# A change to a kernel

A Trainium2 kernel in raw Bass. Each change is traced through the code before it is run; then its result is given, and at the end why.

## The inputs

From the reference program:

~~~python
D_MODEL = 1024
BATCH = 1
SEQ = 1024
DEPTH = 1
ATT_HEADS = 8
ATT_HEAD_DIM = 64
ATT_WIDTH = ATT_HEADS * ATT_HEAD_DIM
Q_BLOCK = 128
CONV_WIDTH = 512
CONV_TAPS = 31
SC_WIDTH = 512
SC_TAPS = 3
N_BRANCH = 3
_IN_SIZES = (ATT_WIDTH, ATT_WIDTH, ATT_WIDTH, ATT_HEADS,
             CONV_WIDTH, CONV_WIDTH, SC_WIDTH, SC_WIDTH, SC_WIDTH)
IN_COLS = sum(_IN_SIZES)
IN_SPLITS = [sum(_IN_SIZES[:i + 1]) for i in range(len(_IN_SIZES) - 1)]
N_EXPERTS = 32
N_GROUPS = 8
EXPERTS_PER_GROUP = N_EXPERTS // N_GROUPS
TOP_K = 2
EXPERT_FF = 512
DISPATCH_BLOCK = 256
DEEPNORM_ALPHA = (2 * DEPTH) ** 0.25
DEEPNORM_BETA = (8 * DEPTH) ** -0.25
LN_EPS = 1e-5
kernel_name = "fox_conformer_shortconv_grouped_moe_deepnorm"
_drawn_inputs = setup_inputs
def setup_inputs(seed: int = 0) -> dict:
    key = jax.random.key(seed)
    ks = jax.random.split(key, 24)
    f32 = jnp.float32
    L, D = DEPTH, D_MODEL
    nrm = lambda k, shape: jax.random.normal(k, shape, f32)
    x = nrm(ks[0], (BATCH, SEQ, D))
    w_in = nrm(ks[1], (L, D, IN_COLS)) * D ** -0.5
    b_forget = 3.0 + 0.1 * nrm(ks[2], (L, ATT_HEADS))
    conv_w = nrm(ks[3], (L, CONV_TAPS, CONV_WIDTH)) * CONV_TAPS ** -0.5
    conv_b = 0.02 * nrm(ks[4], (L, CONV_WIDTH))
    conv_ln_g = 1.0 + 0.02 * nrm(ks[5], (L, CONV_WIDTH))
    conv_ln_b = 0.02 * nrm(ks[6], (L, CONV_WIDTH))
    sc_w = nrm(ks[7], (L, SC_TAPS, SC_WIDTH)) * SC_TAPS ** -0.5
    w_branch = nrm(ks[8], (L, N_BRANCH, ATT_WIDTH, D)) * (ATT_WIDTH ** -0.5 * DEEPNORM_BETA)
    w_gate = nrm(ks[9], (L, N_BRANCH, D, D)) * D ** -0.5
    b_gate = 0.02 * nrm(ks[10], (L, N_BRANCH, D))
    w_out = nrm(ks[11], (L, D, D)) * (D ** -0.5 * DEEPNORM_BETA)
    ln1_g = 1.0 + 0.02 * nrm(ks[12], (L, D))
    ln1_b = 0.02 * nrm(ks[13], (L, D))
    w_up = nrm(ks[14], (L, N_EXPERTS, D, 2 * EXPERT_FF)) * D ** -0.5
    w_down = nrm(ks[15], (L, N_EXPERTS, EXPERT_FF, D)) * (EXPERT_FF ** -0.5 * DEEPNORM_BETA)
    ln2_g = 1.0 + 0.02 * nrm(ks[16], (L, D))
    ln2_b = 0.02 * nrm(ks[17], (L, D))
    w_router = nrm(ks[18], (D, N_EXPERTS)) * D ** -0.5
    b_router = 0.01 * nrm(ks[19], (N_EXPERTS,))
    return {"x": x, "w_in": w_in, "b_forget": b_forget, "conv_w": conv_w,
            "conv_b": conv_b, "conv_ln_g": conv_ln_g, "conv_ln_b": conv_ln_b,
            "sc_w": sc_w, "w_branch": w_branch, "w_gate": w_gate, "b_gate": b_gate,
            "w_out": w_out, "ln1_g": ln1_g, "ln1_b": ln1_b, "w_up": w_up,
            "w_down": w_down, "ln2_g": ln2_g, "ln2_b": ln2_b,
            "w_router": w_router, "b_router": b_router}
def setup_inputs(seed=0):
    import zlib
    import numpy as np
    out = dict(_drawn_inputs(seed))
    spreads = {}
    factors = {'b_forget': 34.808,
     'conv_b': 3.859,
     'conv_ln_g': 4.329,
     'conv_ln_b': 7.729,
     'b_gate': 5.446,
     'ln2_g': 8.203,
     'ln2_b': 8.23}
    for name, (base, spread) in spreads.items():
        noise = np.random.default_rng([zlib.crc32(name.encode()), seed]).standard_normal(out[name].shape)
        drawn = base * np.exp(spread * noise) if base else spread * noise
        out[name] = __import__('jax').numpy.asarray(drawn.astype(out[name].dtype))
    for name, factor in factors.items():
        out[name] = (out[name] * factor).astype(out[name].dtype)
    return out
~~~

## The kernel

This version passes the check below. Parts that the changes do not touch are left out, as marked.

~~~python
import numpy as np
import concourse.bass as bass
from concourse import mybir
from contextlib import ExitStack
FP32 = mybir.dt.float32
FP32R = mybir.dt.float32r
BF16 = mybir.dt.bfloat16
I32 = mybir.dt.int32
ALU = mybir.AluOpType
ACT = mybir.ActivationFunctionType
AX = mybir.AxisListType
P = 128
SEQ = 1024
D = 1024
KT = D // P
TT = SEQ // P
HALF = 512
HEADS, DH = 8, 64
W = 512
CT = W // P
CTAPS, STAPS = 31, 3
NBR = 3
Q0, K0, V0, F0 = 0, W, 2 * W, 3 * W
A0 = F0 + HEADS
G0, B0, C0, H0 = A0 + W, A0 + 2 * W, A0 + 3 * W, A0 + 4 * W
KC = 4
RING = 4
FLO = 32
ROW_CONVW = 0
ROW_SCW = CTAPS
ROW_CONVB = ROW_SCW + STAPS
ROW_LNG = ROW_CONVB + 1
ROW_LNB = ROW_LNG + 1
ROW_BGATE = ROW_LNB + 1
ROWS = ROW_BGATE + NBR * D // W
NE, NG, EPG, TOPK = 32, 8, 4, 2
FF = 512
NBLK = NE + (SEQ * TOPK) // P
NB1 = NBLK + 1
NO_TOK = 4 * SEQ
UPT, DNT = D // P, FF // P
XT = UPT + DNT
RSPL = 6
RING_KB = (80, 88, 96, 104, 144, 152, 160, 168, 176, 116, 192, 132, 124, 184, 64)
GRP = 2
NOV = NB1 - NE
RRAW = len(RING_KB)
STATIC = NE - 1
O_PIECE = 8
ALPHA = 2.0 ** 0.25
EPS = 1e-5
MASKED = -1e30
KB = 1024
PASSES = 3
SUMS0, ADDS0 = 12, 8
LN_D = 5
PAIRS = []
for _r in range(CT):
    PAIRS += [("h", "c", _r), ("b", "q", _r)] + ([("a", "g", _r + 1)] if _r + 1 < CT else []) + [("k", "v", _r)]
# ... lines 60 to 66 stand in the diff
CC = CB + 2 * GT
STEPS = HEADS * TT
ORDER = (7, 0, 6, 1, 5, 2, 4, 3)
PAIRED = {2: 0, 3: 1, 6: 2, 7: 3}
AUG = DH + 4
STREAM = [("g", 0, 0), ("g", 0, 1), ("g", 1, 0), ("g", 1, 1), ("b", 0, 0)]
for _i in range(2, KT):
    STREAM += [("g", _i, 0), ("g", _i, 1), ("b", _i - 1, 0)]
STREAM += [("b", _t, 0) for _t in range(KT - 1, NBR * KT)]
CE = CC + len(STREAM)
POS = {_w: CC + _p for _p, _w in enumerate(STREAM)}
POSTS = dict(h=1 + STAPS, b=1, a=1, k=0)
POST = [1 + sum(POSTS[_p[0]] for _p in PAIRS[:_s + 1]) for _s in range(NP)]
TAPS_AFTER = dict(h=(0, 0, 2, 1, 2, 1, 1), b=(0, 2, 2, 1, 2, 1, 1), a=(1, 2, 1, 1, 2, 1, 1), k=(1, 2, 2, 1, 2, 1, 1))
TAPS = [(0, 1, 2, 1, 1, 0, 0), (0, 0, 1, 1, 2, 1, 1)] + [TAPS_AFTER[PAIRS[_s - 1][0]] for _s in range(2, NP)]
CONV_STORE = {4: 0, 8: 1, 12: 2}
BANKS = (0, 1, 2, 3, 6, 7)
ADDS = ("u2", "u4", "c11", "u3", "c22", "c12", "c21")
DONE_BY = (None, "c22", "u2", "c11", "u3", "c12", "c21")
ACT_OUT = [1 + sum(_p[1] in "gq" for _p in PAIRS[:_s + 1]) for _s in range(NP)]
def program(nc, x, w_in, b_forget, conv_w, conv_b, conv_ln_g, conv_ln_b, sc_w,
            w_branch, w_gate, b_gate, w_out, ln1_g, ln1_b, w_up, w_down,
            ln2_g, ln2_b, w_router, b_router, out):
    ctx = ExitStack()
    base = (nc.sbuf_base + 127) // 128 * 128
    def at(name, shape, dtype, kb):
        return nc.alloc_sbuf_tensor_at(name, shape, dtype, offset=base + int(kb * KB))
    def sem(name):
        return ctx.enter_context(nc.semaphore(name))
    with ctx:
        ctx.enter_context(nc.sbuf_tensor("whole_map", [P, 207 * KB // 4], FP32))
        xt_hi = at("xt_hi", [P, KT, SEQ], FP32R, 0)
        xt_lo = at("xt_lo", [P, KT, SEQ], FP32R, 32)
        x_raw = at("x_raw", [P, TT, D], FP32, 96)
        ts = at("ts", [P, 4, 2, KC, HALF], FP32R, 64)
        x_sum = at("x_sum", [P, 4, KT, P], FP32, 128)
        t_raw = [[at(f"t_raw{m}{j}", [P, KC, P], FP32, kb + 2 * j) for j in range(2)]
                 for m, kb in enumerate((168, 194.75, 180.5, 184.75))]
        qs = [at("qs0", [P, SEQ], FP32, 132), at("qs1", [P, SEQ], FP32, 136)]
        cst = at("cst", [P, SEQ], FP32, 140)
        w_far = at("w_far", [P, KC, P], FP32, 188.75)
        w_s1 = at("w_s1", [P, KC, P], FP32, 190.75)
        w_s2 = at("w_s2", [P, KC, P], FP32, 192.75)
        p1s = at("p1s", [P, HALF], FP32, 194.75)
        u23 = at("u23", [P, HALF], FP32, 196.75)
        u4s = at("u4s", [P, HALF], FP32, 198.75)
        conv = at("conv", [P, CT, SEQ], FP32, 112)
        sc1 = at("sc1", [P, SEQ], FP32, 128)
        q_raw = at("q_raw", [P, SEQ], FP32, 64)
        k_raw = at("k_raw", [P, SEQ], FP32, 68)
        vt_raw = at("vt_raw", [P, SEQ], FP32, 72)
        wf_raw = at("wf_raw", [P, KT, HEADS], FP32, 176.5)
        wf_two = at("wf_two", [P, KT, FLO + HEADS], FP32R, 202.75)
        w_raw = at("w_raw", [P, RING, KC, P], FP32, 144)
        w_hi = at("w_hi", [P, RING, KC, P], FP32R, 152)
        w_lo = at("w_lo", [P, RING, KC, P], FP32R, 160)
        upad = [at("upad0", [P, CTAPS - 1 + SEQ], FP32, 168), at("upad1", [P, CTAPS - 1 + SEQ], FP32, 172.25)]
        sg = at("sg", [P, SEQ], FP32, 176.5)
        hpad = at("hpad", [P, STAPS - 1 + SEQ], FP32, 180.5)
        cbuf = at("cbuf", [P, SEQ], FP32, 184.75)
        scacc = at("scacc", [P, SEQ], FP32, 184.75)
        rows = at("rows", [ROWS, W], FP32, 200.75)
        fz = at("fz", [HEADS, SEQ], FP32, 128)
        fe = at("fe", [HEADS, SEQ], FP32, 132)
        fc = at("fc", [HEADS, SEQ], FP32, 136)
        f_hi = at("f_hi", [HEADS, SEQ], FP32R, 128)
        f_lo = at("f_lo", [HEADS, SEQ], FP32R, 140)
        o_att = at("o_att", [P, CT, SEQ], FP32, 188)
        gate_t = [at("gate_t0", [P, SEQ], FP32, 76), at("gate_t1", [P, SEQ], FP32, 140)]
        q_dup = [at("q_dup0", [P, SEQ], FP32R, 80), at("q_dup1", [P, SEQ], FP32R, 96)]
        k_two = [at("k_two0", [P, SEQ], FP32R, 84), at("k_two1", [P, SEQ], FP32R, 100)]
        q_low = [at("q_low0", [AUG, SEQ], FP32R, 88), at("q_low1", [AUG, SEQ], FP32R, 104)]
        k_aug = [at("k_aug0", [AUG, SEQ], FP32R, 92), at("k_aug1", [AUG, SEQ], FP32R, 108)]
        v_two = at("v_two", [P, TT, 4, DH], FP32R, 132)
        pt_hi = [at("pt_hi0", [P, TT, 2 * P], FP32R, 112), at("pt_hi1", [P, KC, 2 * P], FP32R, 177)]
        pt_lo = [at("pt_lo0", [P, TT, 2 * P], FP32R, 120), at("pt_lo1", [P, KC, 2 * P], FP32R, 181)]
        prob = [at("prob0", [P, SEQ], FP32, 173), at("prob1", [P, HALF], FP32, 128)]
        o_half = at("o_half", [P, 2, 2 * P], FP32, 130)
        ident = at("ident", [P, P], FP32, 204)
        ident_b = at("ident_b", [P, P], BF16, 204.5)
# ... lines 147 to 333 left out
        def chunk(s, j):
            return FIRST + s * UNITS + j
# ... lines 336 to 339 left out
        def by_pool(c):
            return FIRST <= c < CB and (c - FIRST) % UNITS not in LO_DVE
        def wait_lo(e, c):
            if by_pool(c):
                e.wait_ge(lo_pool, sum(by_pool(i) for i in range(c + 1)))
            else:
                e.wait_ge(lo_ok, sum(not by_pool(i) for i in range(min(c + 1, CB))) + max(c + 1 - CB, 0))
        def whole(c):
            if c < FIRST:
# ... lines 349 to 351 left out
            s, j = (c - FIRST) // UNITS, (c - FIRST) % UNITS
            return (w_raw[:, 0], w_s1[:], w_s2[:], w_raw[:, 2], w_raw[:, 1], w_s1[:], w_raw[:, 3] if s % 2 == 0 else w_far[:])[j]
        def raw_loads(c):
            return 1 if c < FIRST else 1 + NP + (c - CB) // RING + 1
# ... lines 356 to 360 left out
        def _(sp):
            def load_x(t):
                sp.dma_start(x_raw[:, t, :], x[0, t * P:(t + 1) * P, :]).then_inc(tile_in[t], 16)
            def raw(c):
                if c < FIRST:
# ... lines 366 to 590 left out
        def _(pool):
# ... lines 592 to 635 left out
            def split_w(c):
                if by_pool(c):
                    pool.wait_ge(hi_ok, c + 1)
                    nc.gpsimd.tensor_tensor(w_lo[:, c % RING], whole(c), w_hi[:, c % RING], ALU.subtract).then_inc(lo_pool, 1)
# ... lines 640 to 658 left out
            for c in range(FIRST, FIRST + 3):
                split_w(c)
# ... lines 661 to 663 left out
            for s in range(NP):
                for j in range(UNITS):
                    if chunk(s, j + 3) < CB:
                        split_w(chunk(s, j + 3))
# ... lines 668 to 787 left out
        def _(pe):
# ... lines 789 to 853 left out
            for c in range(FIRST):
# ... lines 855 to 1184 left out
        def _(act):
# ... lines 1186 to 1191 left out
            def split_w(c):
                if FIRST <= c < CB:
                    s, j = (c - FIRST) // UNITS, (c - FIRST) % UNITS
                    if j in (0, 3, 6):
                        act.wait_ge(raw_in[(0, 2, 3)[j // 3]], 16 * (s + 2))
                    else:
                        act.wait_ge(w_sum, SUMS0 + 4 * s + {1: 1, 2: 2, 4: 3, 5: 4}[j])
                else:
                    act.wait_ge(raw_in[c % RING], 16 * raw_loads(c))
                act.wait_ge(w_used, c + 1)
                nc.scalar.activation(w_hi[:, c % RING], whole(c), ACT.Copy).then_inc(hi_ok, 1)
# ... lines 1203 to 1252 left out
            split_w(0)
            split_w(1)
            split_x_in(4)
            split_x_in(5)
            split_w(2)
            split_x_in(6)
            split_w(3)
# ... lines 1260 to 1267 left out
            for c in range(FIRST, FIRST + 3):
                split_w(c)
            for s in range(NP):
                for j in range(UNITS):
                    if j == 1:
                        keep(s)
                    if chunk(s, j + 3) < CB + 2:
                        split_w(chunk(s, j + 3))
# ... lines 1276 to 1317 left out
            for n in range(STEPS + 2):
# ... lines 1319 to 1331 left out
                if n < STEPS and q < 2:
                    split_w(CB + 2 * (m + 1) + q)
# ... lines 1334 to 1349 left out
            split_w(CC + 2)
            split_w(CC + 3)
            split_w(CC + 4)
            gate(0)
            split_w(CC + 5)
# ... lines 1355 to 1359 left out
            for p, (kind, j, half) in enumerate(STREAM):
# ... lines 1361 to 1364 left out
                if CC + p + 4 < CE:
                    split_w(CC + p + 4)
# ... lines 1367 to 1512 left out
        def _(dve):
# ... lines 1514 to 1546 left out
            def split_w(c):
                dve.wait_ge(hi_ok, c + 1)
                nc.vector.tensor_tensor(w_lo[:, c % RING], whole(c), w_hi[:, c % RING], ALU.subtract).then_inc(lo_ok, 1)
# ... lines 1550 to 1556 left out
                nc.vector.tensor_tensor(t_raw[1][u % 2][:], b[:, KC:KT], t_raw[0][u % 2][:], ALU.subtract).then_inc(c_add, 1)
            def split_t(u):
                for m in range(4):
                    dve.wait_ge(xt_h, TT + 4 * u + m + 1)
                    cut = (slice(None), slice(u * P, (u + 1) * P))
                    nc.vector.tensor_tensor(ts[:, m, 1, :, cut[1]], t_raw[m][u % 2][:], ts[:, m, 0, :, cut[1]], ALU.subtract).then_inc(xt_l, 1)
            def add(s, name):
                one, two, i = PAIRS[s]
                j, held, dst = {"u2": (2, p1s[:], u23[:]), "u4": (1, u23[:], u4s[:]), "c11": (3, p1s[:], dest(s, 0)[:, 0:HALF]),
                                "u3": (4, u23[:], u23[:]), "c22": (1, u23[:], dest(s, 1)[:, HALF:SEQ]),
                                "c12": (5, u4s[:], dest(s, 0)[:, HALF:SEQ]), "c21": (6, u23[:], dest(s, 1)[:, 0:HALF])}[name]
                dve.wait_ge(w_used, RING + chunk(s, j) + 1)
                if name == "u2":
                    dve.wait_ge(p1_ok, s + 1)
                    if s:
                        dve.wait_ge(c_add, added(s - 1, "c21"))
                elif name in ("u4", "u3", "c22"):
                    dve.wait_ge(c_add, added(s, {"u4": "u2", "u3": "u4", "c22": "u3"}[name]))
                kind = one if name in ("c11", "c12") else two if name in ("c22", "c21") else ""
                if kind in ("b", "q"):
                    dve.wait_ge(forget_out, 128)
                    dve.wait_ge(*((sc_out, 16 * i) if kind == "b" else (qkv_out, 48 * i)))
                elif kind in ("k", "v"):
                    dve.wait_ge(qkv_out, 48 * i + (16 if kind == "v" else 0))
                nc.vector.tensor_tensor(dst, ps[:, bank_of(s, j), :], held, ALU.add).then_inc(c_add, 1)
            def finish(s, part, link):
                one, two, i = PAIRS[s]
                if one == "a" and part == 2:
                    dve.wait_ge(act_out, ACT_OUT[s])
                    link(nc.vector.tensor_tensor(dest(s, 0), dest(s, 0), sg[:], ALU.mult))
                elif one in "bh" and part == 0:
                    dve.wait_ge(c_add, added(s, "c21"))
                    link(nc.vector.tensor_tensor(dest(s, 0), dest(s, 0), (scacc if one == "b" else cbuf)[:], ALU.mult))
                if one == "h" and part == 0:
                    dve.wait_ge(consts, 11)
                    link(nc.vector.tensor_scalar(scacc[:], hpad[:, 0:SEQ], col(ROW_SCW, i), None, ALU.mult))
                elif one == "h" and part == 1:
                    for j in range(1, STAPS):
                        link(nc.vector.scalar_tensor_tensor(scacc[:], hpad[:, j:j + SEQ], col(ROW_SCW + j, i), scacc[:], ALU.mult, ALU.add))
            def tap(n, link):
                i, j = n // CTAPS, n % CTAPS
                src = upad[(i + 1) % 2][:, j:j + SEQ]
                if j == 0:
                    link(nc.vector.tensor_scalar(flat(4), src, col(ROW_CONVW, i), col(ROW_CONVB, i), ALU.mult, ALU.add))
                elif j < CTAPS - 1:
                    link(nc.vector.scalar_tensor_tensor(flat(4), src, col(ROW_CONVW + j, i), flat(4), ALU.mult, ALU.add))
                else:
                    if i:
                        dve.wait_ge(conv_out, 16 * i)
                    link(nc.vector.scalar_tensor_tensor(cst[:], src, col(ROW_CONVW + j, i), flat(4), ALU.mult, ALU.add))
            f_link = Chain(f_dve)
            def forget(part):
                if part == 0:
                    dve.wait_ge(f_act, 4)
                    f_link(nc.vector.scalar_tensor_tensor(fz[:], fz[:], 0.0, fe[:], ALU.min, ALU.subtract))
                    f_link(nc.vector.memset(fe[:], 1.0))
                elif part == 1:
                    f_link(nc.vector.tensor_tensor_scan(fc[:], fe[:], fz[:], 0.0, ALU.mult, ALU.add))
                elif part == 2:
                    f_link(nc.vector.tensor_copy(f_hi[:], fc[:]))
                    f_link(nc.vector.tensor_tensor(f_lo[:], fc[:], f_hi[:], ALU.subtract))
                    f_link(nc.vector.memset(fc[:], -1.0))
            for t in range(4):
                split_x_in(t)
            split_w(0)
            split_w(1)
            split_x_in(4)
            x_sums(0)
            split_x_in(5)
            split_w(2)
            x_sums(1)
            split_x_in(6)
            split_w(3)
            split_x_in(7)
            split_t(0)
            x_sums(2)
            split_t(1)
            dve.wait_ge(wf_ok, 1)
            nc.vector.tensor_tensor(wf_two[:, :, FLO:], wf_raw[:], wf_two[:, :, 0:HEADS], ALU.subtract).then_inc(wf_ok, 1)
            x_sums(3)
            split_t(2)
            split_t(3)
            first_out()
            columns()
            conv_link, post_link = Chain(conv_chain), Chain(post, 1)
            done, ready = 0, 1
            for s in range(NP):
                for j in range(UNITS):
                    if j == 0 and s:
                        add(s - 1, "c21")
                    if j == 3:
                        add(s, "u2")
                        add(s, "u4")
                    elif j == 4:
                        add(s, "c11")
                    elif j == 5:
                        add(s, "u3")
                        add(s, "c22")
                    elif j == 6:
                        add(s, "c12")
                    if j < 3 and s:
                        finish(s - 1, j, post_link)
                        if j == 2 and PAIRS[s - 1][0] == "a":
                            ready += 1
                    c = chunk(s, j + 3)
                    if c < CB and not by_pool(c):
                        split_w(c)
                    if s == 0 and j == 1:
                        dve.wait_ge(f_act, 1)
                        nc.vector.tensor_tensor(fz[:], flat(6)[0:HEADS, :], fe[:], ALU.add).then_inc(f_mm, 1)
                    if (s, j) in ((0, 5), (0, 6), (1, 0)):
                        forget(((0, 5), (0, 6), (1, 0)).index((s, j)))
                    for _ in range(TAPS[s][j]):
                        if done < ready * CTAPS:
                            tap(done, conv_link)
                            done += 1
                assert PAIRS[s][0] != "a" or done >= (PAIRS[s][2] - 1) * CTAPS
            add(NP - 1, "c21")
            while done < CT * CTAPS:
                tap(done, conv_link)
                done += 1
            split_w(CB)
            split_w(CB + 1)
            def maximum(n):
                dve.wait_ge(s_ok, n + 1)
                nc.vector.tensor_reduce(rmax[:, n % 2:n % 2 + 1], s_bank(n)[:, 0:ntiles(ORDER[n % TT]) * P], AX.X, ALU.max,
                                        negate=True).then_inc(max_ok, 1)
            def normalize(n):
                dve.wait_ge(exp_ok, n + 1)
                nc.vector.reciprocal(rinv[:, n % 2:n % 2 + 1], rsum[:, n % 2:n % 2 + 1]).then_inc(inv_ok, 1)
                dve.wait_ge(inv_ok, n + 1)
                cut = prob[n % 2][:, 0:ntiles(ORDER[n % TT]) * P]
                nc.vector.tensor_scalar(cut, cut, rinv[:, n % 2:n % 2 + 1], None, ALU.mult).then_inc(norm_ok, 1)
            def split_pt(n):
                r = ORDER[n % TT]
                dve.wait_ge(pt_h, n + 1)
                cut = (slice(None), slice(0, ntiles(r)), slice((r % 2) * P, (r % 2 + 1) * P))
                nc.vector.tensor_tensor(pt_lo[n % 2][cut], tiles(4)[:, 0:ntiles(r), :], pt_hi[n % 2][cut], ALU.subtract).then_inc(pt_l, 1)
            def split_v(i, half):
                dve.wait_ge(v_h, 2 * i + 2 - half)
                rows_ = slice(half * KC, (half + 1) * KC)
                nc.vector.tensor_tensor(v_two[:, rows_, 1:3, :], tiles(4)[:, KC:2 * KC, :].rearrange("p k (u d) -> p k u d", d=DH),
                                        v_two[:, rows_, 0:4:3, :], ALU.subtract).then_inc(v_l, 1)
            def output(n):
                head, r, j = n // TT, ORDER[n % TT], attended(n)
                u = head % 2
                part = slice(u * DH, (u + 1) * DH)
                dve.wait_ge(o_up, j + 1)
                a = r // 2 * 2 * P
                nc.vector.tensor_tensor(o_att[part, head // 2, a:a + 2 * P], o_bank(j)[part, :], o_half[part, j % 2, :], ALU.add).then_inc(o_sum, 1)
            for n in range(STEPS + 2):
                i, g, m, q = n // (2 * TT), n % (2 * TT), n // 4, n % 4
                if n < STEPS:
                    maximum(n)
                if n >= 2:
                    split_pt(n - 2)
                if n < STEPS:
                    normalize(n)
                if n >= 3 and (n - 3) % TT in PAIRED:
                    output(n - 3)
                if n < STEPS and g in (1, 3):
                    split_v(i, 1 if g == 1 else 0)
                if n < STEPS and q < 2:
                    split_w(CB + 2 * (m + 1) + q)
            def split_wo(k):
                dve.wait_ge(wo_h, k + 1)
# ... lines 1723 to 1739 left out
            split_w(CC + 2)
            split_w(CC + 3)
            split_w(CC + 4)
            split_w(CC + 5)
# ... lines 1744 to 1750 left out
            for p, (kind, j, half) in enumerate(STREAM):
# ... lines 1752 to 1755 left out
                if CC + p + 4 < CE:
                    split_w(CC + p + 4)
# ... lines 1758 to 2054 left out
~~~

## The check

Each version is built for the chip and then run in the instruction-level simulator with its race detector on. The run must end, and the outputs must be finite and agree with the reference within bounds. A version can fail by a data race, a semaphore race, a deadlock, NaN or inf, wrong values, a read of memory that it has not written, or a refusal by the build. The simulator fills memory that was never written with NaN and refuses most reads of bytes that still belong to an earlier tile.

## Change 1, to the kernel above

~~~diff
--- before.py
+++ after.py
@@ -60,7 +60,7 @@
 NP = len(PAIRS)
 UNITS = 7
 FIRST = 4
-LO_DVE = ()
+LO_DVE = (0,)
 COL = dict(g=G0, a=A0, c=C0, h=H0, b=B0, q=Q0, k=K0, v=V0)
 CB = FIRST + NP * UNITS
 GT = 2 * KT
~~~

### Trace

1. The diff has one hunk: `LO_DVE = ()` becomes `LO_DVE = (0,)`. It alters `by_pool(c)` for every chunk below `CB` with `(c - FIRST) % 7 == 0`. That touches who writes `w_lo[:, c % RING]` for those chunks (Pool or DVE), the counts in `wait_lo` on `lo_pool` and `lo_ok`, and the branch `if c < CB and not by_pool(c)` in the DVE loop. No buffer, bank or shape changes.

2. Numbers. `PAIRS` gets 4 entries for `_r` = 0, 1, 2 and 3 for `_r` = 3, so NP = 15 and CB = 4 + 15·7 = 109. The chunks that move to DVE are 4, 11, 18, ..., 102: 15 of them, one per pair at unit 0.

3. Pool side. `split_w` begins `if by_pool(c)`, so Pool now skips the moved chunks. Its prologue `for c in range(FIRST, FIRST + 3)` covers 4, 5, 6: chunk 4 is skipped, 5 and 6 are done. `lo_pool` loses one increment per pair, and `sum(by_pool(i) for i in range(c + 1))` loses the same: for chunk 5 the count is 1, which is Pool's first increment. The Pool count closes.

4. Is the moved instruction legal on DVE? `nc.vector.tensor_tensor(w_lo[:, c % RING], whole(c), w_hi[:, c % RING], ALU.subtract)` takes SBUF operands on all partitions, the same form used for chunks 0 to 3. For unit 0, `whole(c)` is `w_raw[:, 0]`. Its data is ordered by `hi_ok >= c+1`, since ACT waited for `raw_in[0]` and `w_used >= c+1` before it wrote `w_hi`. That closes. Whether the loader of `w_raw[:, 0]` also waits for the DVE reader lies in lines left out.

5. Which chunks does DVE split? In program order before the loop: `split_w(0)`, `split_w(1)`, `split_w(2)`, `split_w(3)`, so `lo_ok` reaches 4. Then `first_out()`, `columns()`, and the loop begins. There `c = chunk(s, j + 3)`:
 - s=0, j=0: c = 7, unit 3, by Pool.
 - s=0, j=1..3: c = 8, 9, 10, by Pool.
 - s=0, j=4: c = 11, unit 0, `split_w(11)`.
 - s=7, j=4: c = chunk(7, 7) = 60, unit 0 of pair 8, split.
 - s=14, j=4: c = 109, which is not below CB, nothing.
 DVE thus covers 11, 18, ..., 102: 14 chunks, against 15 moved.

6. Who splits chunk 4? The loop runs three units ahead and starts at 7. Pool and ACT each have `for c in range(FIRST, FIRST + 3): split_w(c)`; the printed DVE stream has no such prologue between `columns()` and the loop. The bodies of `first_out` and `columns` are left out, but the printed calls show nothing that splits chunk 4. So no printed instruction writes `w_lo[:, 0]` for chunk 4.

7. What does the reader wait for? `wait_lo(e, 4)` takes the else branch: `lo_ok >= sum(not by_pool(i) for i in range(5))` = 5 (chunks 0, 1, 2, 3, 4). The PE body is left out, but `wait_lo` is the helper that orders a reader of `w_lo` after its writer. At that point `lo_ok` is 4.

8. Can the fifth increment come from chunk 11? DVE reaches `split_w(11)` at s=0, j=4, after `add(0, "u2")` at j=3. That add does `dve.wait_ge(w_used, RING + chunk(s, j) + 1)` with unit 2: 4 + 6 + 1 = 11, so PE must have used chunk 6. PE takes its chunks in order, so chunk 6 follows chunk 4, whose wait is on `lo_ok >= 5`. Even past the adds, `split_w(11)` needs `hi_ok >= 12`, and ACT's `split_w(11)` waits for `w_used >= 12`, chunk 7 used. Both paths return to PE. The cycle is closed: PE waits for `lo_ok` 5, DVE waits for `w_used` 11.

9. Remaining places. Later counts are also one short: for CB the wait asks 19 + 1 = 20, while DVE would have given 4 + 14 + 1 = 19. That agrees with one missing split. ACT stalls on `w_used` once chunk 7 or 8 awaits a free slot, and Pool stalls on `hi_ok`; neither can increment `lo_ok`.

10. Weighing. The missing DVE split of chunk 4 is certain on every schedule and met at the first pair. Values or stale `w_lo` data would matter only if PE did not wait, which the purpose of `wait_lo` argues against. The only reserve is an unseen split in a left-out helper. The forecast is that the run stops with PE, DVE, ACT and Pool waiting on each other.

Verdict before the run: it deadlocks (chance of passing: 4 in 100).

### Result

The version deadlocked.

~~~text
DeadlockException: Deadlock detected!
simulate(): machine quiescent with 32 timeline(s) still parked — deadlock:
  core 0 I-11341: parked on SemWait { wait: SyncWait { sync_type: semaphore, id: 118, ant_name: Some("w_used"), wait_mode: sem_ge_imm, wait_value: Some(9), wait_reg: None }, receive_overhead_ns: 4 }
  core 0 I-1338: parked on SemWait { wait: SyncWait { sync_type: semaphore, id: 116, ant_name: Some("hi_ok"), wait_mode: sem_ge_imm, wait_value: Some(9), wait_reg: None }, receive_overhead_ns: 35 }
  core 0 I-14324: parked on SemWait { wait: SyncWait { sync_type: semaphore, id: 118, ant_name: Some("w_used"), wait_mode: sem_ge_imm, wait_value: Some(11), wait_reg: None }, receive_overhead_ns: 11 }
  core 0 I-2595: parked on SemWait { wait: SyncWait { sync_type: semaphore, id: 117, ant_name: Some("lo_ok"), wait_mode: sem_ge_imm, wait_value: Some(5), wait_reg: None }, receive_overhead_ns: 29 }
[cut]
~~~

## Trying a fix

Step 6 found the fault: nothing splits chunk 4. I-2595 waits for `lo_ok` 5 and I-14324 for `w_used` 11, the pair of steps 7 and 8; the message is cut. DVE lacks the prologue that Pool and ACT have, so the repair adds it before the loop.

~~~diff
--- before.py
+++ after.py
@@ -1639,4 +1639,7 @@
             first_out()
             columns()
+            for c in range(FIRST, FIRST + 3):
+                if not by_pool(c):
+                    split_w(c)
             conv_link, post_link = Chain(conv_chain), Chain(post, 1)
             done, ready = 0, 1
~~~

The added split raises `lo_ok` from 4 to 5 before chunk 11 raises it to 6, and the count for `CB` closes at 20. DVE already passed `columns()` in the failed run, so it reaches the new lines. The remaining risk is a left-out loader that may order its reuse of `w_raw[:, 0]` only after Pool, a race the deadlock would have hidden. The run more likely passes. Chance of passing: 78 in 100.

The patched version passed the check.

The run confirms that chunk 4 lacked its DVE split and shows no race over `w_raw[:, 0]` in the simulator; the patched version was not run on a chip. The patch cures the fault, since the missing data are now written and `lo_ok` gets its fifth increment. It gives up no part of the change: all 15 moved chunks are split by DVE. That DVE had passed `columns()` rests on matching I-14324 to `add(0, "u2")`, which is likely. No other printed place needs mending.

## Why change 1 failed

The rule comes from the code: the low part of every chunk must be written by the engine that `by_pool` assigns to it, because `wait_lo` counts the chunk on that engine's semaphore. Before the change `LO_DVE = ()` left the whole stretch to Pool, whose prologue covered its first three chunks. A chip would hang too, since the debugging page of the Trainium skill names unsatisfiable semaphore waits as a cause of hangs (not run).

The trace in hindsight. The forecast was right, by the true cause. Step 6 decided it, and step 8 closed the cycle. Step 9 is loose in "once chunk 7 or 8 awaits a free slot": `split_w(7)` needs `w_used` 8, which chunk 3 meets, so of the two only chunk 8 can stay blocked. The printed `w_used` 9 is the value `split_w(8)` needs, but `keep(0)`, whose body is left out, stands before it in ACT's stream and may be the call that is parked.

Steps 6 to 8 leaned on left-out lines: the helper bodies, the PE body and its chunk order. The printed `lo_ok` 5 settles that the helpers add no split before that wait. Step 4's doubt about reloading `w_raw[:, 0]` is settled for the simulator only, by the patched version, which keeps `LO_DVE = (0,)`.

To carry over. When a change moves pieces of work from one engine to another by a predicate, check that the new owner covers every piece the old one did, the prologue of a loop that runs ahead included, and compare the increments given with the count the waiter asks for.
